# A change to a kernel

A Trainium2 kernel in raw Bass. Each change is traced through the code before it is run; then its result is given, and at the end why.

## The inputs

From the reference program:

~~~python
D_MODEL = 1024
BATCH = 1
SEQ = 1024
DEPTH = 1
DEC_BATCH = 8
DEC_SEQ = 4
PAST_LEN = 8192
PAGE_SIZE = 128
HGRN_KD = 128
HGRN_HEADS = D_MODEL // HGRN_KD
HGRN_VD = D_MODEL // HGRN_HEADS
HGRN_K = HGRN_HEADS * HGRN_KD
HGRN_V = HGRN_HEADS * HGRN_VD
CHUNK = 16
CONV_DIM = D_MODEL
CONV_WIDTH = 31
D_FF = -(-8 * D_MODEL // (3 * 256)) * 256
EPS = 1e-6
IN_SIZES = (HGRN_K, HGRN_K, HGRN_V, HGRN_V, CONV_DIM, CONV_DIM, D_MODEL, D_MODEL)
IN_COLS = sum(IN_SIZES)
IN_SPLITS = tuple(int(s) for s in np.cumsum(IN_SIZES)[:-1])
kernel_name = "hgrn2_conformer_gated_hybrid_step"
_drawn_inputs = setup_inputs
def setup_inputs(seed: int = 0) -> dict:
    key = jax.random.key(seed)
    ks = jax.random.split(key, 24)
    f32 = jnp.float32
    nrm = lambda k, shape, s: jax.random.normal(k, shape, f32) * s
    d = D_MODEL
    return {
        "x_prompt": nrm(ks[0], (BATCH, SEQ, d), 1.0),
        "x_sample": nrm(ks[1], (DEC_BATCH, DEC_SEQ, d), 1.0),
        "state_hgrn": nrm(ks[2], (DEPTH, DEC_BATCH, HGRN_HEADS, HGRN_KD, HGRN_VD), 0.5),
        "state_conv": nrm(ks[3], (DEPTH, DEC_BATCH, CONV_WIDTH - 1, CONV_DIM), 0.5),
        "c_prompt": nrm(ks[4], (BATCH, d), 1.0),
        "c_sample": nrm(ks[5], (DEC_BATCH, d), 1.0),
        "w_ada": nrm(ks[6], (DEPTH, d, 6 * d), 0.5 * d ** -0.5),
        "b_ada": nrm(ks[7], (DEPTH, 6 * d), 0.02),
        "norm_mix_w": 1.0 + nrm(ks[8], (DEPTH, d), 0.02),
        "w_in": nrm(ks[9], (DEPTH, d, IN_COLS), d ** -0.5),
        "b_in": nrm(ks[10], (DEPTH, IN_COLS), 0.02),
        "lb_logits": nrm(ks[11], (DEPTH + 1, HGRN_K), 1.0),
        "hgrn_norm_w": 1.0 + nrm(ks[12], (DEPTH, HGRN_V), 0.02),
        "conv_dw_w": nrm(ks[13], (DEPTH, CONV_WIDTH, CONV_DIM), CONV_WIDTH ** -0.5),
        "conv_dw_b": nrm(ks[14], (DEPTH, CONV_DIM), 0.02),
        "conv_ln_w": 1.0 + nrm(ks[15], (DEPTH, CONV_DIM), 0.02),
        "conv_ln_b": nrm(ks[16], (DEPTH, CONV_DIM), 0.02),
        "w_out": nrm(ks[17], (DEPTH, HGRN_V + CONV_DIM, d), (HGRN_V + CONV_DIM) ** -0.5),
        "norm_ffn_w": 1.0 + nrm(ks[18], (DEPTH, d), 0.02),
        "w_ffn_in": nrm(ks[19], (DEPTH, d, 2 * D_FF), d ** -0.5),
        "w_ffn_out": nrm(ks[20], (DEPTH, D_FF, d), D_FF ** -0.5),
        "norm_final_w": 1.0 + nrm(ks[21], (d,), 0.02),
    }
def setup_inputs(seed=0):
    import zlib
    import numpy as np
    out = dict(_drawn_inputs(seed))
    spreads = {}
    factors = {'norm_mix_w': 2.902,
     'hgrn_norm_w': 8.0,
     'conv_dw_b': 8.0,
     'conv_ln_w': 8.0,
     'conv_ln_b': 8.0,
     'norm_ffn_w': 8.0,
     'norm_final_w': 2.747}
    for name, (base, spread) in spreads.items():
        noise = np.random.default_rng([zlib.crc32(name.encode()), seed]).standard_normal(out[name].shape)
        drawn = base * np.exp(spread * noise) if base else spread * noise
        out[name] = __import__('jax').numpy.asarray(drawn.astype(out[name].dtype))
    for name, factor in factors.items():
        out[name] = (out[name] * factor).astype(out[name].dtype)
    return out
~~~

## The kernel

This version passes the check below. Parts that the changes do not touch are left out, as marked.

~~~python
from contextlib import ExitStack
import concourse.bass as bass
from concourse import mybir
F32, F32R, I32 = mybir.dt.float32, mybir.dt.float32r, mybir.dt.int32
ACT = mybir.ActivationFunctionType
ALU = mybir.AluOpType
ds = bass.ds
P = 128
D = 1024
NJ = D // P
TP = 1024
NS, LS = 8, 4
TS = NS * LS
T = TP + TS
G, GW = 3, T // 3
NC = TP // P
LV = 7
HB = P // 2
TAPS = 31
HIST = TAPS - 1
# ... lines 21 to 23 left out
NF = FF // P
NSEQ = 1 + NS
EPS = 1e-6
SQ, SF, SV, SOG, SA, SB, SGA, SGB = range(8)
ORDER = (SB, SA, SV, SQ, SF, SOG, SGA)
NT = len(ORDER)
SH1, SC1, G1, SH2, SC2, G2 = range(6)
NADA = 4
V_BIN, V_MIX, V_HN, V_DWB, V_LNW, V_LNB, V_FFN, V_FIN = 0, 64, 72, 80, 88, 96, 104, 112
NVA = 120
V_ADA, V_LB0, V_LB1 = NVA, NVA + 48, NVA + 56
NVB = 64
V_DW = NVA + NVB
NDW = TAPS * NJ
NVEC = V_DW + NDW
# ... lines 39 to 42 left out
SLOTS = 4
N_ADA1 = N_LV + 4
ADA_AT = {N_MISC: 0, N_ADA1: 1, N_SATT: 2, N_KTS: 3}
ADA_BACK = {N_ADA1: 0, N_SATT: 1, N_KTS: 2, N_OT2: 3}
ACT_FILLS = (N_VT0, N_VT1, N_KT0, N_KT1, N_O0, N_O1, N_OS)
# ... lines 48 to 54 stand in the diff
           ("rec", N_OS), ("lnr", 2)] + [("rec", n) for n in range(N_KVS0, NFILL)])
# ... lines 56 to 68 left out
TAIL_AT = {f: n for n, f in enumerate((0, 2, 4, 5, 7, 8, 10, 11))}
# ... lines 70 to 80 stand in the diff
M_FIRST = (6, 7, 12, 13, 4, 5, 14, 15, 10, 11, 8, 9, 0, 1, 2, 3)
# ... lines 82 to 84 left out
ROW_PARTS = ((0, 512), (512, 512), (1024, TS))
class Idx:
    def __init__(self, n, i=None, per=0):
        assert per % 2 == 0
        self.n, self.i, self.per = n, i, per
    def __add__(self, m):
        return Idx(self.n + m, self.i, self.per)
    @property
    def v(self):
        return self.n if self.i is None else self.i * self.per + self.n
    @property
    def half(self):
        return self.n // 2 if self.i is None else self.i * (self.per // 2) + self.n // 2
    @property
    def par(self):
        return self.n % 2
def wait(eng, sem, value):
    if isinstance(value, int) and value <= 0:
        return
    eng.wait_ge(sem, value)
# ... lines 105 to 126 left out
        self.eng, self.chain, self.n, self.last, self.met = eng, chain, 0, None, met
    def do(self, ins):
        ins.then_inc(self.chain, 1)
        self.n += 1
        self.last = (self.chain, self.n)
    def tell(self, ins, sem, value):
        ins.then_inc(sem, 1)
        self.last = (sem, value)
    def settle(self):
        if self.last:
            self.eng.wait_ge(*self.last)
# ... lines 138 to 144 left out
        self.n, self.last = 0, None
def program(nc, x_prompt, x_sample, state_hgrn, state_conv, c_prompt, c_sample, w_ada, b_ada, norm_mix_w, w_in, b_in,
# ... lines 147 to 149 left out
    win_v, wada_v, wout_v, wfi_v, wfo_v = (
        w[0].rearrange("(k p) n -> p k n", p=P) for w in (w_in, w_ada, w_out, w_ffn_in, w_ffn_out))
    merged = nc.dram_tensor("merged_scratch", (2 * NJ, P, T), F32, kind="Internal").ap()
    xt_dram = nc.dram_tensor("xt_scratch", (NJ, P, T), F32, kind="Internal").ap()
    hist_dram = nc.dram_tensor("hist_scratch", (NJ, P, NS * HIST), F32, kind="Internal").ap()
    def at(name, shape, dt, offset):
        return nc.alloc_sbuf_tensor_at(name, shape, dt, offset=offset)
# ... lines 157 to 168 left out
    EIGHT = NJ * T * 4
    A1 = 16512
    A2, B1, C1, C2, WR = (A1 + n * EIGHT for n in range(1, 6))
    DD, END = WR + 6 * 4096, nc.sbuf_usable_end
    LOW = (nc.sbuf_base + 31) // 32 * 32
# ... lines 174 to 179 stand in the diff
    h2_hi, h2_lo = at("h2_hi", [P, NJ, T], F32R, A1), at("h2_lo", [P, NJ, T], F32R, A2)
    act_hi, act_lo = at("act_hi", [P, NF, GW], F32R, B1), at("act_lo", [P, NF, GW], F32R, B1 + NF * GW * 4)
    ystage = at("ystage", [P, D], F32, B1 + (2 * NF + 1) * GW * 4)
    w_raw = [at(f"w_raw{i}", [P, 8, P], F32, WR + i * 4096) for i in range(2)]
    w_hi = [at(f"w_hi{i}", [P, 8, P], F32R, WR + (2 + i) * 4096) for i in range(2)]
    w_lo = [at(f"w_lo{i}", [P, 8, P], F32R, WR + (4 + i) * 4096) for i in range(2)]
    d = Place(DD, END)
    ta, tb = d("ta", [P, T]), d("tb", [P, T])
    tab = (ta, tb)
    ysum = d("ysum", [P, T])
    vec = d("vec", [P, NVEC])
    mod = d("mod", [P, 6 * NJ, NSEQ])
    low_place = Place(LOW, A1)
    ct = low_place("ct", [P, NJ, P // 4])
    fold = low_place("fold", [P, NSEQ])
    ident, ones = d("ident", [P, P]), d("ones", [P, 1])
    am = d("am", [P, NJ, NSEQ])
    lbs = d("lbs", [P, 4, NJ])
    ms9, rs9 = d("ms9", [P, NC + 1]), d("rs9", [P, NC + 1])
# ... lines 199 to 221 left out
    eps = low_place("eps", [P, 1])
    mhalf = low_place("mhalf", [P, NC + 1])
    h2buf = low_place("h2buf", [P, GW])
    vblk = at("vblk", [2 * TS, NS // 2, P], F32, r.where["ktok"])
    mbuf = [at(f"mbuf{i}", [P, GW], F32, low_place.where["otok"] + i * GW * 4) for i in range(MBUF)]
# ... lines 227 to 240 stand in the diff
        return ctx.enter_context(nc.semaphore(name))
    def two(name):
        return [sem(f"{name}{i}") for i in range(2)]
    w_loaded = two("w_loaded")
    w_hi_ready, w_split = sem("w_hi_ready"), sem("w_split")
    block_done = sem("block_done")
    z_free = two("z_free")
    fill_done, fill_evac = sem("fill_done"), two("fill_evac")
# ... lines 249 to 258 left out
    vchain, gchain = sem("vchain"), sem("gchain")
# ... lines 260 to 270 stand in the diff
    centred, ln_squared, ln_added, ln_recip = sem("centred"), sem("ln_squared"), sem("ln_added"), sem("ln_recip")
# ... lines 272 to 275 left out
    xr_loaded = [sem(f"xr_loaded{i}") for i in range(2 * G)]
# ... lines 277 to 282 left out
    def zfree(tile):
        return z_free[tile.par], tile.half + 1
# ... lines 285 to 298 left out
    def seqs(ap):
        return ap.rearrange("p (s t) -> p s t", t=LS)
    def per_seq(ap):
        return ap.unsqueeze(2).to_broadcast([P, NS, LS])
# ... lines 303 to 307 left out
            T // 2 + T // 4 + 224, T // 2 + T // 4 + 240)
# ... lines 309 to 316 stand in the diff
        return slice(g * GW, (g + 1) * GW)
# ... lines 318 to 325 left out
    with ctx:
        block = ctx.enter_context(nc.Block())
        @block.sync
        def _(sp):
            def load_block(b, src, n=8):
                wait_apart(sp, met, w_split, b.v if b.i is None and b.n < 2 else (b + (-1)).v)
                sp.dma_start(w_raw[b.par][:, 0:n, :], src).then_inc(w_loaded[b.par], 16)
            sp.dma_start(crow[0:1, :], c_prompt).then_inc(c_loaded, 16)
            sp.dma_start(crow[1:NSEQ, :], c_sample).then_inc(c_loaded, 16)
# ... lines 335 to 351 stand in the diff
                           (V_LNW, conv_ln_w), (V_LNB, conv_ln_b), (V_FFN, norm_ffn_w)):
                rows(row, 0, w[0].rearrange("(r c) -> r c", c=P))
            rows(V_FIN, 0, norm_final_w.rearrange("(r c) -> r c", c=P))
            rows(0, 1, b_ada[0].rearrange("(r c) -> r c", c=P))
            rows(V_LB0 - NVA, 1, lb_logits.rearrange("l (r c) -> (l r) c", c=P))
# ... lines 357 to 384 stand in the diff
                wait_apart(sp, met, *evac(fill))
                sp.dma_start(cv_prompt[0, 0, :, ds(hh.v * P, P)], urow[0:HIST, :]).then_inc(u_stored, 16)
# ... lines 387 to 396 left out
            def load_s0(hh):
                wait(sp, s0_stored, hh.v * 16)
# ... lines 399 to 410 left out
            def recurrence_io(j, hh, f, before, f_before):
# ... lines 412 to 415 left out
                if hh is not None:
# ... lines 417 to 426 left out
                    if j == 6:
# ... lines 428 to 436 stand in the diff
                        if not rec:
# ... lines 438 to 443 left out
            def load_m(c):
                g, m = divmod(c, M2)
                if g:
                    wait(sp, m_split, c - MBUF + 1)
# ... lines 448 to 524 left out
            def store_y(g, c):
                c0, m = CHUNKS[c]
                sp.wait_ge(*evac(Idx(R_Y + R_Y_GRP * g + 2 * c + 3)))
                t0 = g * GW + c0
# ... lines 529 to 551 left out
            sp.wait_ge(y_staged, 16 * (G - 1) * len(CHUNKS))
# ... lines 553 to 558 left out
        @block.tensor
# ... lines 560 to 624 stand in the diff
                for kt in range(n):
                    if before_row is not None:
# ... lines 627 to 631 left out
                    if kt == n - 1:
                        last.then_inc(block_done, 1)
                    for s in range(slots.count(kt)):
# ... lines 635 to 649 stand in the diff
                return transpose(out, in_, ident[0:m, 0:m])
# ... lines 651 to 664 left out
            def rec_fill(n, hh, fill, of):
                def ready(m):
                    pe.wait_ge(operands_ready, hh.v * NREADY + m)
                def read(m):
# ... lines 669 to 741 left out
                elif n == N_KVS0:
                    ready(R_VBLK)
                    both = bank, small(fill + 1)
                    mm(both[0][:, :], ktok_s[0:TS, :], vblk[0:TS, :, :], start=True, stop=True).then_inc(fill_done, 1)
# ... lines 746 to 758 left out
            def token_sums(bank, row, n):
                for c in range(0, n, P):
                    m = min(P, n - c)
# ... lines 762 to 776 stand in the diff
                n = at[0] - (at[0] > LAST_PAUSE)
                at[0] += 1
# ... lines 779 to 786 left out
                if kind == "mu":
                    if m == 0:
                        pe.wait_ge(ysum_ready, NJ)
                    t0, w = ROW_PARTS[m]
# ... lines 791 to 835 left out
            for g in range(G):
# ... lines 837 to 854 left out
                def hidden(kk):
                    return lambda kt: pe.wait_ge(a_ready, NF * g + 8 * kk + kt + 1)
                with pe.Fori(0, NJ // 2) as i:
                    for n in range(2):
                        t = Idx(T_FFN + T_GRP * g + NF + n, i, 2)
                        pe.wait_ge(*zfree(t + (-2)))
# ... lines 861 to 868 left out
        def _(dve):
            V = nc.vector
            st = Steps(dve, vchain, met)
# ... lines 872 to 952 stand in the diff
                dve.wait_ge(w_hi_ready, b.v + 1)
                st.tell(V.tensor_tensor(w_lo[b.par][:, 0:n, :], w_raw[b.par][:, 0:n, :],
                                        w_hi[b.par][:, 0:n, :].bitcast(F32), ALU.subtract), w_split, b.v + 1)
# ... lines 956 to 1110 left out
            def tile_read(j, h, t0):
                t = t0 + j
                kind = ORDER[j]
                if kind == SA:
                    dve.wait_ge(*zfree(t + (-1)))
                    dve.wait_ge(block_done, t.v + 1)
# ... lines 1117 to 1125 left out
                elif kind == SF:
                    dve.wait_ge(*zfree(t))
                    st.do(V.tensor_scalar(f[:, :], ta[:, :], lbcol(1, h.v), lbcol(0, h.v), ALU.mult, ALU.add))
                    st.tell(V.tensor_scalar(k[:, :], ta[:, :], lbcol(2, h.v), lbcol(1, h.v), ALU.mult, ALU.add),
                            fk_ready, h.v + 1)
# ... lines 1131 to 1138 stand in the diff
                        slot = SLOTS * j + s
                        n = fill_in_slot(slot)
                        if n == 0 and rec and h.i is None:
# ... lines 1142 to 1150 stand in the diff
            heads(dve, body, st.restart)
# ... lines 1152 to 1161 left out
            def scale(n):
# ... lines 1163 to 1295 left out
            for g in range(G):
# ... lines 1297 to 1334 left out
                def ffn_out(n, i, last_pass):
# ... lines 1336 to 1352 left out
                    count = j.v + NJ * g + 1
# ... lines 1354 to 1373 left out
        def _(act):
            A = nc.scalar.activation
            def hi(b, n=8):
                act.wait_ge(*loaded(b))
                if not (b.i is None and b.n < 2):
                    act.wait_ge(block_done, (b + (-1)).v)
                A(w_hi[b.par][:, 0:n, :], w_raw[b.par][:, 0:n, :], ACT.Copy).then_inc(w_hi_ready, 1)
            def root(parts, ready):
                for n, (m, cols) in enumerate(parts):
                    last = A(rs9[0:m, cols], ms9[0:m, cols], ACT.Sqrt)
                last.then_inc(ready, 1)
# ... lines 1385 to 1410 stand in the diff
                z, bias = z3(t.par), column(V_BIN + kind * NJ, h.v)
                if kind == SB:
                    wait(act, gate_ready, h.v)
                    A(g3(tb[:, :]), z, ACT.Sigmoid, bias=bias).then_inc(zfree(t)[0], 1)
                elif kind == SV:
                    if before is not None:
                        act.wait_ge(fill_done, (before + N_MISC).v + 1)
                    A(g3(v[:, :]), z, ACT.Identity, bias=bias).then_inc(zfree(t)[0], 1)
                elif kind == SQ:
                    act.wait_ge(u_ready, h.v + 1)
                    A(g3(tb[:, :]), z, ACT.Sigmoid, bias=bias).then_inc(sig_ready, 1)
                elif kind == SF:
                    act.wait_ge(samples_done, h.v + 1)
                    A(g3(ta[:, :]), z, ACT.Sigmoid, bias=bias).then_inc(zfree(t)[0], 1)
                elif kind == SOG:
                    act.wait_ge(*zfree(t + (-2)))
# ... lines 1427 to 1435 left out
            def fill_read(n, hh, fill):
                bank = R[fill.par]
                left, count = evac(fill)
                act.wait_ge(fill_done, fill.v + 1)
                if n in (N_VT0, N_VT1, N_KT0, N_KT1):
                    out, c = (vtok, 4 * (n - N_VT0)) if n < N_LV else (ktok, 4 * (n - N_KT0))
                    A(out[:, c:c + 4, :], bank[:, :].rearrange("p (c n) -> p c n", c=4), ACT.Copy).then_inc(left, 1)
                    return
                out, c, m = (otok_s, 0, 2) if n == N_OS else (otok, 4 * (n - N_O0), 4)
                col = 4 * (n - N_O0)
# ... lines 1446 to 1448 left out
                A(out[:, c:c + m, :], bank[:, 0:m * P].rearrange("p (c n) -> p c n", c=m), ACT.Copy).then_inc(left, 1)
                if n == N_OS:
                    act.wait_ge(o_squared, 3 * hh.v + 3)
                    A(ors[:, :], oss[:, :], ACT.Sqrt, bias=eps[:, :], scale=1.0 / P).then_inc(o_root, 1)
            def scale(hh):
                act.wait_ge(o_recip, hh.v + 1)
                for c in range(NC + 2):
                    own = otok[:, c, :] if c < NC else otok_s[:, c - NC, :]
                    last = A(own, own, ACT.Identity, scale=ors[:, c:c + 1])
# ... lines 1458 to 1464 stand in the diff
                        tile_read(SGA, h + (-1), t0 + (-1), None)
# ... lines 1466 to 1476 left out
            def gate_b(n):
                t = Idx(ZT + n)
                act.wait_ge(block_done, t.n + 1)
# ... lines 1480 to 1605 left out
        def _(pool):
            Q = nc.gpsimd
            st = Steps(pool, gchain, met)
            def low(b):
                pool.wait_ge(w_hi_ready, b.v + 1)
                st.tell(Q.tensor_tensor(w_lo[b.par][:, :, :], w_raw[b.par][:, :, :], w_hi[b.par][:, :, :].bitcast(F32),
                                        ALU.subtract), w_split, b.v + 1)
# ... lines 1613 to 1616 left out
            st.do(Q.memset(ident[:, :], 0.0))
# ... lines 1618 to 1633 stand in the diff
                    st.do(Q.memset(buf, 0.0))
                st.do(Q.memset(S[0:2 * TS, LVB, 0:2 * NS], 1.0))
# ... lines 1636 to 1728 left out
            def root(g):
                pool.wait_ge(*evac(Idx(R_X2 + 2 * g)))
                m = GW - 2 * P
                st.do(Q.tensor_tensor(rs9[:, 0:2], ms9[:, 0:2], mhalf[:, 0:2], ALU.pow))
                st.tell(Q.tensor_tensor(rs9[0:m, 2:3], ms9[0:m, 2:3], mhalf[0:m, 2:3], ALU.pow), x2_recip, g + 1)
# ... lines 1734 to 1776 left out
~~~

## The check

Each version is built for the chip and then run in the instruction-level simulator with its race detector on. The run must end, and the outputs must be finite and agree with the reference within bounds. A version can fail by a data race, a semaphore race, a deadlock, NaN or inf, wrong values, a read of memory that it has not written, or a refusal by the build. The simulator fills memory that was never written with NaN and refuses most reads of bytes that still belong to an earlier tile.

## Change 1, to the kernel above

~~~diff
--- before.py
+++ after.py
@@ -48,7 +48,7 @@
 ADA_COL, BACK_COL = 384, 368
 NREADY = LV + 2
 R_START, R_LEVEL, R_VBLK = 1, 2, LV + 2
-CONV_SLOT = 8
+CONV_SLOT, CONV_SLOT0, TAP_SLOT0 = 8, 14, 12
 REC7 = NFILL * (NJ - 1)
 LAST = ([("rec", n) for n in range(N_LV)] + [("mu", n) for n in range(3)] + [("rec", n) for n in range(N_LV, N_KV0)]
         + [("lnss", 0), ("rec", N_KV0), ("rec", N_KV1), ("lnr", 0), ("rec", N_O0), ("rec", N_O1), ("lnr", 1),
@@ -70,11 +70,10 @@
 STORE_AT = (7, 10, 13)
 PEELED = 14
 CHUNKS = tuple((c * P, min(P, GW - c * P)) for c in range((GW + P - 1) // P))
-P0_C, P0_VEC, P0_X = 0, 1, 2
-P0_HIST = P0_X + 2 * (NC + 1)
-P0_ADA = P0_HIST + 4
-P0_ROWS = P0_ADA + 1
-N0 = P0_ROWS + 3
+N_TURNS = 2 * (NC + 1)
+XN = 8
+WADA = 3
+HIST_SLOT = 2 * SLOTS
 XBUF = 4
 M2 = 2 * NJ
 MBUF = 7
@@ -174,6 +173,7 @@
     h_hi, h_lo = at("h_hi", [P, NJ, T], F32R, A1), at("h_lo", [P, NJ, T], F32R, A2)
     xt = at("xt", [P, NJ, T], F32, B1)
     yb = at("yb", [P, NJ, T], F32, B1)
+    xn, xh = at("xn", [P, XN, D], F32, A1), at("xh", [P, NJ, T], F32, A2)
     m_lo = [at("m_lo_a", [P, NJ, T], F32R, A1), at("m_lo_b", [P, NJ, T], F32R, A2)]
     m_hi = [at("m_hi_a", [P, NJ, T], F32R, C1), at("m_hi_b", [P, NJ, T], F32R, B1)]
     x2 = at("x2", [P, NJ, T], F32, C2)
@@ -227,14 +227,14 @@
     assert MBUF * GW * 4 <= (2 * NC + 4) * P * 4
     murow = at("murow", [P, T], F32, r.where["up"])
     e = Place(C1, WR)
-    ada_w = [e(f"ada_w{i}", [P, 8, 2 * P]) for i in range(2)]
+    crow = e("crow", [NSEQ, D])
+    hrow = e("hrow", [NS // 2 * HIST, 2, D])
+    csig = e("csig", [NSEQ, D])
+    ht = e("ht", [P, NJ, NS * HIST])
+    ada_w = [e(f"ada_w{i}", [P, 2, 8, P]) for i in range(WADA)]
     xrow = [e(f"xrow{i}", [P, D]) for i in range(XBUF)]
-    hrow = e("hrow", [NS // 2 * HIST, 2, D])
-    ht = e("ht", [P, NJ, NS * HIST])
-    crow, csig = e("crow", [NSEQ, D]), e("csig", [NSEQ, D])
     vrow = e("vrow", [P, 4, P])
-    xsq = e("xsq", [P, T])
-    hbuf = (ta, tb, xsq)
+    hbuf = (ta, tb, ysum)
     Z = [ctx.enter_context(nc.psum_tensor(f"Z{i}", [P, G, 512], F32)) for i in range(2)]
     R = [ctx.enter_context(nc.psum_tensor(f"R{i}", [P, 512], F32)) for i in range(2)]
     def sem(name):
@@ -260,11 +260,15 @@
     rows_loaded, c_loaded, hrow_loaded, hist_copied = (
         sem("rows_loaded"), sem("c_loaded"), sem("hrow_loaded"), sem("hist_copied"))
     x_loaded = [sem(f"x_loaded{i}") for i in range(XBUF)]
-    adaw_loaded, adaw_used, adaw_read = two("adaw_loaded"), sem("adaw_used"), sem("adaw_read")
+    adaw_loaded = [sem(f"adaw_loaded{i}") for i in range(WADA)]
+    ada_done, mod_read, am_ready = sem("ada_done"), sem("mod_read"), sem("am_ready")
+    x_turned, x_evac, xn_scaled, xn_turned, xn_evac = (
+        sem("x_turned"), sem("x_evac"), sem("xn_scaled"), sem("xn_turned"), sem("xn_evac"))
+    hist_turned, hist_evac = sem("hist_turned"), sem("hist_evac")
     csig_ready, c_ready, x_squared = (
         sem("csig_ready"), sem("c_ready"), sem("x_squared"))
     p0_done, p0_evac = sem("p0_done"), sem("p0_evac")
-    ms_ready, rms_root, rms_ready = sem("ms_ready"), sem("rms_root"), sem("rms_ready")
+    rms_ready = sem("rms_ready")
     lb_in, lb_exp = sem("lb_in"), sem("lb_exp")
     h_full, h_hi_ready, h_ready = sem("h_full"), sem("h_hi_ready"), sem("h_ready")
     xt_stored, ht_stored = sem("xt_stored"), sem("ht_stored")
@@ -309,8 +313,13 @@
     def totals(l):
         n = (T, T // 2, T // 4, 128, 64, 32, 16, 8)[l]
         return f[:, 0:T] if l == 0 else tot[:, T_AT[l]:T_AT[l] + n]
-    def p0_bank(n):
-        return Z[n // 3 % 2][:, n % 3, :]
+    def tokens(t):
+        return P if t < NC else TS
+    def turn_bank(normed, n):
+        return Z[normed][:, n % 3, :]
+    def turned(tensor, n):
+        t, hf = divmod(n, 2)
+        return tensor[:, 4 * hf:4 * hf + 4, t * P:t * P + tokens(t)]
     def rec7(n):
         return Idx(REC7 + LAST_AT[("rec", n)])
     def group(g):
@@ -335,17 +344,19 @@
             def load_x(t):
                 if t >= XBUF:
                     sp.wait_ge(x_squared, t - XBUF + 1)
-                    sp.wait_ge(p0_done, P0_X + 2 * (t - XBUF + 1))
+                    sp.wait_ge(xn_scaled, t - XBUF + 1)
+                    sp.wait_ge(x_turned, 2 * (t - XBUF + 1))
                 n = P if t < NC else TS
                 src = x_prompt[0, t * P:(t + 1) * P, :] if t < NC else x_sample.rearrange("s t d -> (s t) d")
                 sp.dma_start(xrow[t % XBUF][0:n, :], src).then_inc(x_loaded[t % XBUF], 16)
-            def load_ada_cols(n):
-                if n >= 2:
-                    sp.wait_ge(adaw_used, n - 1)
-                sp.dma_start(ada_w[n % 2][:, :, :], wada_v[:, :, n * 2 * P:(n + 1) * 2 * P]) \
-                    .then_inc(adaw_loaded[n % 2], 16)
-            load_x(0)
-            load_x(1)
+            def load_mod(j):
+                if j >= WADA:
+                    sp.wait_ge(ada_done, j - WADA + 1)
+                for sec in (SH1, SC1):
+                    sp.dma_start(ada_w[j % WADA][:, sec, :, :], wada_v[:, :, sec * D + j * P:sec * D + (j + 1) * P]) \
+                        .then_inc(adaw_loaded[j % WADA], 16)
+            for t in range(XBUF):
+                load_x(t)
             def rows(row, tile, src):
                 sp.dma_start(vrow[row:row + src.shape[0], tile, :], src).then_inc(rows_loaded, 16)
             for row, w in ((V_BIN, b_in), (V_MIX, norm_mix_w), (V_HN, hgrn_norm_w), (V_DWB, conv_dw_b),
@@ -357,28 +368,22 @@
             taps = conv_dw_w[0].rearrange("t (r c) -> (t r) c", c=P)
             for n in range(2):
                 rows(0, 2 + n, taps[n * NDW // 2:(n + 1) * NDW // 2, :])
-            load_ada_cols(0)
-            load_x(2)
-            load_ada_cols(1)
-            load_x(3)
+            load_mod(0)
+            for t in range(XBUF, NC + 1):
+                load_x(t)
+            load_mod(1)
+            for b in range(2):
+                load_block(Idx(b), win_v[:, :, ORDER[b] * D:ORDER[b] * D + P])
+            for j in range(2, NJ):
+                load_mod(j)
             old = state_conv[0].rearrange("(two s) w d -> two (s w) d", two=2)
             for m in range(2):
                 sp.dma_start(hrow[:, m, :], old[m]).then_inc(hrow_loaded, 16)
-            for n in range(2, 8):
-                load_ada_cols(n)
-                if n + 2 <= NC:
-                    load_x(n + 2)
-            for b in range(2):
-                load_block(Idx(b), win_v[:, :, ORDER[b] * D:ORDER[b] * D + P])
+            sp.wait_ge(x_evac, N_TURNS)
+            sp.dma_start(xt_dram.rearrange("j p t -> p j t"), xt[:, :, :]).then_inc(xt_stored, 16)
             sp.dma_start(cv_sample[0, :, 0:HIST - LS, :], state_conv[0, :, LS:HIST, :]).then_inc(hist_copied, 16)
-            sp.wait_ge(p0_evac, P0_ROWS)
-            sp.dma_start(hist_dram.rearrange("j p w -> p j w"), ht[:, :, :]).then_inc(ht_stored, 16)
-            sp.dma_start(xt_dram.rearrange("j p t -> p j t"), xt[:, :, :]).then_inc(xt_stored, 16)
-            sp.wait_ge(ht_stored, 16)
-            sp.wait_ge(xt_stored, 16)
-            sp.wait_ge(x_squared, NC + 1)
+            sp.wait_ge(ada_done, NJ)
             sp.wait_ge(h_ready, NJ)
-            sp.wait_ge(adaw_used, 8)
             def load_ada(hh, p):
                 sp.dma_start(aw[:, :, :], wada_v[:, :, ds(hh.v * P + (G1 + p) * D, P)]).then_inc(ada_loaded, 16)
             def store_urow(hh, fill):
@@ -428,9 +433,13 @@
                         store_state(hh, f + N_KV1)
             def body(h, t0, f, rec):
                 for j in range(NT):
-                    load_block(t0 + j, win_v[:, :, ds(h.v * P + ORDER[j] * D, P)]) if not (
-                        h.i is None and h.n == 0 and j < 2) else None
-                    if j == 1:
+                    first = h.i is None and h.n == 0
+                    load_block(t0 + j, win_v[:, :, ds(h.v * P + ORDER[j] * D, P)]) if not (first and j < 2) else None
+                    if j == (3 if first else 1):
+                        if first:
+                            sp.wait_ge(hist_evac, 4)
+                            sp.dma_start(hist_dram.rearrange("j p w -> p j w"), ht[:, :, :]).then_inc(ht_stored, 16)
+                            sp.wait_ge(ht_stored, 16)
                         wait(sp, conv_done, h.v)
                         sp.dma_start(us[:, :, 0:HIST], hist_dram[ds(h.v, 1), :, :].rearrange(
                             "o p (s w) -> (o p) s w", w=HIST)).then_inc(hist_loaded, 16)
@@ -560,65 +569,78 @@
         def _(pe):
             mm, transpose = nc.tensor.matmul, nc.tensor.transpose
             pe.wait_ge(const_ready, 2)
-            def fill0(n):
-                if n >= 6:
-                    pe.wait_ge(p0_evac, n - 5)
-                return p0_bank(n)
             pe.wait_ge(c_ready, 1)
-            bank = fill0(P0_C)
             for j in range(NJ):
-                last = transpose(bank[:, j * NSEQ:(j + 1) * NSEQ], crow[:, j * P:(j + 1) * P], ident[0:NSEQ, 0:NSEQ])
+                last = transpose(R[0][:, j * NSEQ:(j + 1) * NSEQ], crow[:, j * P:(j + 1) * P], ident[0:NSEQ, 0:NSEQ])
             last.then_inc(p0_done, 1)
-            pe.wait_ge(rows_loaded, 16 * 12)
-            bank, col = fill0(P0_VEC), 0
-            for tile, n in enumerate((NVA, NVB, NDW // 2, NDW // 2)):
-                last = transpose(bank[:, col:col + n], vrow[0:n, tile, :], ident[0:n, 0:n])
-                col += n
-            last.then_inc(p0_done, 1)
-            def ada_cols(n):
-                pe.wait_ge(adaw_loaded[n % 2], 16 * (n // 2 + 1))
-                if n >= 2:
-                    pe.wait_ge(adaw_read, n - 1)
-                for kt in range(NJ):
-                    last = mm(R[n % 2][0:NSEQ, 0:2 * P], ct[:, kt, 0:NSEQ], ada_w[n % 2][:, kt, :],
-                              start=kt == 0, stop=kt == NJ - 1)
-                last.then_inc(adaw_used, 1)
-            pe.wait_ge(p0_evac, P0_C + 1)
+            def vectors():
+                pe.wait_ge(rows_loaded, 16 * 12)
+                col = 0
+                for tile, n in enumerate((NVA, NVB, NDW // 2, NDW // 2)):
+                    last = transpose(R[1][:, col:col + n], vrow[0:n, tile, :], ident[0:n, 0:n])
+                    col += n
+                last.then_inc(p0_done, 1)
+            def turn(t, row, normed, done, read):
+                m = tokens(t)
+                for n in range(2 * t, 2 * t + 2):
+                    wait(pe, read, n - 2)
+                    bank = turn_bank(normed, n)
+                    for j in range(4):
+                        last = transpose(bank[:, j * m:(j + 1) * m], row[0:m, (4 * (n % 2) + j) * P:(4 * (n % 2) + j + 1) * P],
+                                         ident[0:m, 0:m])
+                    last.then_inc(done, 1)
+            def turn_normed(t):
+                pe.wait_ge(xn_scaled, t + 1)
+                turn(t, xn[:, t % XN, :], 1, xn_turned, xn_evac)
             for t in range(NC + 1):
                 pe.wait_ge(x_loaded[t % XBUF], 16 * (t // XBUF + 1))
-                m = P if t < NC else TS
-                for hf in range(2):
-                    bank = fill0(P0_X + 2 * t + hf)
-                    for j in range(4):
-                        last = transpose(bank[:, j * m:(j + 1) * m],
-                                         xrow[t % XBUF][0:m, (4 * hf + j) * P:(4 * hf + j + 1) * P], ident[0:m, 0:m])
-                    last.then_inc(p0_done, 1)
-                if t < 8:
-                    ada_cols(t)
-            pe.wait_ge(hrow_loaded, 32)
-            m = NS // 2 * HIST
-            for n in range(4):
-                bank = fill0(P0_HIST + n)
+                turn(t, xrow[t % XBUF], 0, x_turned, x_evac)
+                if t:
+                    turn_normed(t - 1)
+                if t == 2:
+                    vectors()
+            turn_normed(NC)
+            def conditioning(j):
+                pe.wait_ge(adaw_loaded[j % WADA], 32 * (j // WADA + 1))
+                if j < 2:
+                    pe.wait_ge(p0_evac, 2)
+                wait(pe, mod_read, j - 1)
+                for sec in (SH1, SC1):
+                    for kt in range(NJ):
+                        last = mm(R[j % 2][:, sec * 16:sec * 16 + NSEQ], ada_w[j % WADA][:, sec, kt, :],
+                                  ct[:, kt, 0:NSEQ], start=kt == 0, stop=kt == NJ - 1)
+                last.then_inc(ada_done, 1)
+            def first_tiles():
+                pe.wait_ge(x_evac, N_TURNS)
+                pe.wait_ge(xn_evac, N_TURNS)
+                for j in range(2):
+                    conditioning(j)
+                for kt in range(NJ):
+                    if kt + 2 < NJ:
+                        conditioning(kt + 2)
+                    if kt == 0:
+                        pe.wait_ge(w_split, 2)
+                    pe.wait_ge(h_ready, kt + 1)
+                    for b in range(2):
+                        for m, (w, x) in enumerate(((w_hi[b], h_hi), (w_hi[b], h_lo), (w_lo[b], h_hi))):
+                            for g in range(G):
+                                last = mm(Z[b][:, g, 0:GW], w[:, kt, :], x[:, kt, g * GW:(g + 1) * GW],
+                                          start=kt == 0 and m == 0, stop=kt == NJ - 1 and m == 2)
+                        if kt == NJ - 1:
+                            last.then_inc(block_done, 1)
+            def hist_turn(n):
+                if n == 0:
+                    pe.wait_ge(hrow_loaded, 32)
+                    pe.wait_ge(mod_read, NJ)
+                wait(pe, hist_evac, n - 1)
+                m = NS // 2 * HIST
                 for j in range(2):
                     for row_tile in range(2):
                         c = (2 * j + row_tile) * m
-                        last = transpose(bank[:, c:c + m], hrow[:, row_tile, (2 * n + j) * P:(2 * n + j + 1) * P],
+                        last = transpose(R[n % 2][:, c:c + m], hrow[:, row_tile, (2 * n + j) * P:(2 * n + j + 1) * P],
                                          ident[0:m, 0:m])
-                last.then_inc(p0_done, 1)
-            bank = fill0(P0_ADA)
-            pe.wait_ge(adaw_read, 8)
-            for j in range(2 * NJ):
-                last = transpose(bank[:, j * NSEQ:(j + 1) * NSEQ],
-                                 tab[j // NJ][0:NSEQ, j % NJ * P:(j % NJ + 1) * P], ident[0:NSEQ, 0:NSEQ])
-            last.then_inc(p0_done, 1)
-            pe.wait_ge(rms_ready, 1)
-            for n, (t0, w) in enumerate(ROW_PARTS):
-                bank = fill0(P0_ROWS + n)
-                for c in range(0, w, P):
-                    m = min(P, w - c)
-                    last = mm(bank[:, c:c + m], rs9[0:m, (t0 + c) // P:(t0 + c) // P + 1].to_broadcast([m, P]),
-                              ident[0:m, 0:m], start=True, stop=True)
-                last.then_inc(p0_done, 1)
+                last.then_inc(hist_turned, 1)
+            first_tiles()
             def products(b, outs, n, hi, lo, first, last_block, at_slot=None, slots=(), before_row=None):
                 whi, wlo = w_hi[b.par], w_lo[b.par]
                 pe.wait_ge(w_split, b.v + 1)
@@ -635,15 +657,14 @@
                         at_slot()
             def z_tile(b, at_slot=None, slots=(), before_row=None):
                 t = b
-                if t.i is None and t.n < 2:
-                    pe.wait_ge(p0_evac, N0)
-                else:
-                    pe.wait_ge(*zfree(t + (-2)))
+                pe.wait_ge(*zfree(t + (-2)))
                 products(b, [Z[t.par][:, g, 0:GW] for g in range(G)], NJ,
                          lambda kt, g: h_hi[:, kt, g * GW:(g + 1) * GW], lambda kt, g: h_lo[:, kt, g * GW:(g + 1) * GW],
                          True, True, at_slot, slots, before_row)
             def small(fill):
-                if not (fill.i is None and fill.n < 2):
+                if fill.i is None and fill.n < 2:
+                    pe.wait_ge(hist_evac, 4)
+                else:
                     pe.wait_ge(*evac(fill + (-2)))
                 return R[fill.par]
             def tr(out, in_, m):
@@ -762,15 +783,17 @@
                     last = mm(bank[0:m, c // P:c // P + 1], row[:, c:c + m], ones[:, :], start=True, stop=True)
                 return last
             def body(h, t0, f, rec):
-                at = [0]
+                first = h.i is None and h.n == 0
+                at = [HIST_SLOT if first else 0]
                 def slot():
+                    if first and at[0] < HIST_SLOT + 4:
+                        hist_turn(at[0] - HIST_SLOT)
                     n = fill_in_slot(at[0])
                     if rec and n is not None:
                         rec_fill(n, h + (-1), f + n, lambda m: f + m)
                     at[0] += 1
-                for j in range(NT):
-                    first = h.i is None and h.n == 0 and j == 0
-                    z_tile(t0 + j, slot, (1, 3, 5, 7), (lambda kt: pe.wait_ge(h_ready, kt + 1)) if first else None)
+                for j in range(2 if first else 0, NT):
+                    z_tile(t0 + j, slot, (1, 3, 5, 7))
             heads(pe, body, lambda: None)
             at = [0]
             def last_slot():
@@ -872,81 +895,74 @@
             dve.wait_ge(c_loaded, 32)
             dve.wait_ge(csig_ready, 1)
             st.tell(V.tensor_tensor(crow[:, :], crow[:, :], csig[:, :], ALU.mult), c_ready, 1)
-            def evac0(n, out, in_):
+            def first_evac(n, out, in_):
                 dve.wait_ge(p0_done, n + 1)
                 st.tell(V.tensor_copy(out, in_), p0_evac, n + 1)
-            evac0(P0_C, ct[:, :, 0:NSEQ], p0_bank(P0_C)[:, 0:NJ * NSEQ].rearrange("p (j s) -> p j s", s=NSEQ))
-            evac0(P0_VEC, vec[:, :], p0_bank(P0_VEC)[:, 0:NVEC])
+            first_evac(0, ct[:, :, 0:NSEQ], R[0][:, 0:NJ * NSEQ].rearrange("p (j s) -> p j s", s=NSEQ))
             def scales(sec, w):
                 st.settle()
                 st.do(V.tensor_scalar(am[:, :, :], mod[:, sec * NJ:(sec + 1) * NJ, :], 1.0, None, ALU.add))
                 st.settle()
                 st.do(V.tensor_tensor(am[:, :, :], am[:, :, :], vec[:, w:w + NJ].unsqueeze(2).to_broadcast(
                     [P, NJ, NSEQ]), ALU.mult))
-            l0, l1 = vec[:, V_LB0:V_LB0 + NJ], vec[:, V_LB1:V_LB1 + NJ]
-            st.settle()
-            st.do(V.tensor_tensor(lbs[:, 3, :], l0, l1, ALU.max))
-            st.settle()
-            st.do(V.tensor_tensor(lbs[:, 0, :], l0, lbs[:, 3, :], ALU.subtract))
-            st.tell(V.tensor_tensor(lbs[:, 1, :], l1, lbs[:, 3, :], ALU.subtract), lb_in, 1)
+            def lower_bounds_in():
+                l0, l1 = vec[:, V_LB0:V_LB0 + NJ], vec[:, V_LB1:V_LB1 + NJ]
+                st.settle()
+                st.do(V.tensor_tensor(lbs[:, 3, :], l0, l1, ALU.max))
+                st.settle()
+                st.do(V.tensor_tensor(lbs[:, 0, :], l0, lbs[:, 3, :], ALU.subtract))
+                st.tell(V.tensor_tensor(lbs[:, 1, :], l1, lbs[:, 3, :], ALU.subtract), lb_in, 1)
+            def lower_bounds():
+                dve.wait_ge(lb_exp, 1)
+                st.do(V.tensor_tensor(lbs[:, 3, :], lbs[:, 0, :], lbs[:, 1, :], ALU.add))
+                st.settle()
+                st.do(V.reciprocal(lbs[:, 3, :], lbs[:, 3, :]))
+                st.settle()
+                st.do(V.tensor_tensor(lbs[:, 0, :], lbs[:, 0, :], lbs[:, 3, :], ALU.mult))
+                st.settle()
+                st.do(V.tensor_scalar(lbs[:, 1, :], lbs[:, 0, :], -1.0, 1.0, ALU.mult, ALU.add))
+                st.do(V.tensor_scalar(lbs[:, 2, :], lbs[:, 0, :], 1.0, None, ALU.subtract))
+            def normed_evac(t):
+                for n in range(2 * t, 2 * t + 2):
+                    dve.wait_ge(xn_turned, n + 1)
+                    st.tell(V.tensor_copy(turned(xh, n), turn_bank(1, n)[:, 0:4 * tokens(t)].rearrange(
+                        "p (j t) -> p j t", j=4)), xn_evac, n + 1)
             for t in range(NC + 1):
-                m = P if t < NC else TS
-                for hf in range(2):
-                    n = P0_X + 2 * t + hf
-                    evac0(n, xt[:, 4 * hf:4 * hf + 4, t * P:t * P + m],
-                          p0_bank(n)[:, 0:4 * m].rearrange("p (j t) -> p j t", j=4))
-                if t < 8:
-                    dve.wait_ge(adaw_used, t + 1)
-                    st.tell(V.tensor_copy(tab[t // 4][0:NSEQ, t % 4 * 2 * P:(t % 4 + 1) * 2 * P],
-                                          R[t % 2][0:NSEQ, 0:2 * P]),
-                            adaw_read, t + 1)
-            dve.wait_ge(x_squared, NC + 1)
-            st.do(V.tensor_scalar(ms9[:, 0:NC], ms9[:, 0:NC], 1.0 / D, EPS, ALU.mult, ALU.add))
-            st.tell(V.tensor_scalar(ms9[0:TS, NC:NC + 1], ms9[0:TS, NC:NC + 1], 1.0 / D, EPS, ALU.mult, ALU.add),
-                    ms_ready, 1)
-            for n in range(4):
-                evac0(P0_HIST + n, ht[:, 2 * n:2 * n + 2, :].rearrange("p j w -> p (j w)"),
-                      p0_bank(P0_HIST + n)[:, 0:2 * NS * HIST])
-            dve.wait_ge(p0_done, P0_ADA + 1)
-            st.tell(V.tensor_tensor(mod[:, 0:2 * NJ, :],
-                                    p0_bank(P0_ADA)[:, 0:2 * NJ * NSEQ].rearrange("p (j s) -> p j s", s=NSEQ),
-                                    vec[:, V_ADA:V_ADA + 2 * NJ].unsqueeze(2).to_broadcast([P, 2 * NJ, NSEQ]),
-                                    ALU.add), p0_evac, P0_ADA + 1)
-            scales(SC1, V_MIX)
-            dve.wait_ge(lb_exp, 1)
-            st.do(V.tensor_tensor(lbs[:, 3, :], lbs[:, 0, :], lbs[:, 1, :], ALU.add))
-            st.settle()
-            st.do(V.reciprocal(lbs[:, 3, :], lbs[:, 3, :]))
-            st.settle()
-            st.do(V.tensor_tensor(lbs[:, 0, :], lbs[:, 0, :], lbs[:, 3, :], ALU.mult))
-            st.settle()
-            st.do(V.tensor_scalar(lbs[:, 1, :], lbs[:, 0, :], -1.0, 1.0, ALU.mult, ALU.add))
-            st.do(V.tensor_scalar(lbs[:, 2, :], lbs[:, 0, :], 1.0, None, ALU.subtract))
-            dve.wait_ge(rms_root, 1)
-            st.do(V.reciprocal(rs9[:, 0:NC], rs9[:, 0:NC]))
-            st.tell(V.reciprocal(rs9[0:TS, NC:NC + 1], rs9[0:TS, NC:NC + 1]), rms_ready, 1)
-            for n, (t0, w) in enumerate(ROW_PARTS):
-                evac0(P0_ROWS + n, ysum[:, t0:t0 + w], p0_bank(P0_ROWS + n)[:, 0:w])
-            def modulate(out, x, row, j, shift, t0, t1, full, count):
-                n = min(t1, TP) - t0
-                ins = V.scalar_tensor_tensor(out[:, 0:n], x[:, 0:n], am[:, j, 0:1], row[:, 0:n], ALU.mult, ALU.mult)
-                if t1 <= TP:
-                    st.tell(ins, full, count)
-                    return
-                st.do(ins)
-                s = seqs(out[:, n:n + TS])
-                st.do(V.tensor_tensor(s, seqs(x[:, n:n + TS]), seqs(row[:, n:n + TS]), ALU.mult))
-                st.settle()
-                st.do(V.tensor_tensor(s, s, per_seq(am[:, j, 1:NSEQ]), ALU.mult))
-                st.settle()
-                st.tell(V.tensor_tensor(s, s, per_seq(mod[:, shift * NJ + j, 1:NSEQ]), ALU.add), full, count)
-            st.settle()
+                m = tokens(t)
+                dve.wait_ge(rms_ready, t + 1)
+                wait(dve, xn_turned, 2 * (t - XN + 1))
+                st.tell(V.tensor_scalar(xn[0:m, t % XN, :], xrow[t % XBUF][0:m, :], rs9[0:m, t:t + 1], None, ALU.mult),
+                        xn_scaled, t + 1)
+                if t:
+                    normed_evac(t - 1)
+                if t == 3:
+                    first_evac(1, vec[:, :], R[1][:, 0:NVEC])
+                    lower_bounds_in()
+            normed_evac(NC)
+            lower_bounds()
+            def modulate(j):
+                def add_bias(sec):
+                    return V.tensor_scalar(mod[:, sec * NJ + j, :], R[j % 2][:, sec * 16:sec * 16 + NSEQ],
+                                           vec[:, V_ADA + sec * NJ + j:V_ADA + sec * NJ + j + 1], None, ALU.add)
+                dve.wait_ge(ada_done, j + 1)
+                st.do(add_bias(SH1))
+                st.tell(add_bias(SC1), mod_read, j + 1)
+                st.settle()
+                st.tell(V.tensor_scalar(am[:, j, :], mod[:, SC1 * NJ + j, :], ones[:, :], vec[:, V_MIX + j:V_MIX + j + 1],
+                                        ALU.add, ALU.mult), am_ready, j + 1)
+                st.settle()
+                buf = hbuf[j % 3]
+                st.do(V.tensor_scalar(buf[:, 0:TP], xh[:, j, 0:TP], am[:, j, 0:1], mod[:, SH1 * NJ + j, 0:1],
+                                      ALU.mult, ALU.add))
+                s = seqs(buf[:, TP:T])
+                st.do(V.tensor_tensor(s, seqs(xh[:, j, TP:T]), per_seq(am[:, j, 1:NSEQ]), ALU.mult))
+                st.settle()
+                st.tell(V.tensor_tensor(s, s, per_seq(mod[:, SH1 * NJ + j, 1:NSEQ]), ALU.add), h_full, j + 1)
+                dve.wait_ge(h_hi_ready, j + 1)
+                st.tell(V.tensor_tensor(h_lo[:, j, :], buf[:, 0:T], h_hi[:, j, :].bitcast(F32), ALU.subtract), h_ready,
+                        j + 1)
             for j in range(NJ):
-                wait(dve, h_ready, j - 2)
-                modulate(hbuf[j % 3][:, 0:T], xt[:, j, :], ysum[:, :], j, SH1, 0, T, h_full, j + 1)
-            dve.wait_ge(h_ready, NJ)
-            dve.wait_ge(xt_stored, 16)
-            dve.wait_ge(ht_stored, 16)
+                modulate(j)
             st.do(V.memset(up[:, 0:HIST], 0.0))
             st.restart()
             def low(b, n=8):
@@ -1131,8 +1147,11 @@
             def body(h, t0, fl, rec):
                 taps = iter(range(TAPS))
                 hh = h + (-1)
+                first = h.i is None and h.n == 0
+                conv_at, taps_from = (CONV_SLOT0, TAP_SLOT0) if first else (CONV_SLOT, CONV_SLOT + 1)
                 for j in range(NT):
-                    low(t0 + (j + 1))
+                    if not (first and j == 0):
+                        low(t0 + (j + 1))
                     if j:
                         tile_read(j - 1, h, t0)
                     for s in range(SLOTS):
@@ -1142,9 +1161,16 @@
                             dve.wait_ge(masks_ready, 1)
                         if rec and n is not None:
                             rec_evac(n, hh, fl + n)
-                        if slot == CONV_SLOT:
+                        if first and HIST_SLOT <= slot < HIST_SLOT + 4:
+                            n = slot - HIST_SLOT
+                            dve.wait_ge(hist_turned, n + 1)
+                            st.tell(V.tensor_copy(ht[:, 2 * n:2 * n + 2, :].rearrange("p j w -> p (j w)"),
+                                                  R[n % 2][:, 0:2 * NS * HIST]), hist_evac, n + 1)
+                        if slot == conv_at:
                             conv_samples(h)
-                        elif slot > CONV_SLOT:
+                        if slot >= taps_from:
+                            if first and slot == taps_from:
+                                dve.wait_ge(xt_stored, 16)
                             for tap in (next(taps, None), next(taps, None)):
                                 if tap is not None:
                                     conv_tap(tap, h)
@@ -1385,26 +1411,32 @@
             NINE = ((P, slice(0, NC)), (TS, slice(NC, NC + 1)))
             act.wait_ge(c_loaded, 32)
             A(csig[:, :], crow[:, :], ACT.Sigmoid).then_inc(csig_ready, 1)
+            def turned_evac(t):
+                for n in range(2 * t, 2 * t + 2):
+                    act.wait_ge(x_turned, n + 1)
+                    A(turned(xt, n), turn_bank(0, n)[:, 0:4 * tokens(t)].rearrange("p (j t) -> p j t", j=4),
+                      ACT.Copy).then_inc(x_evac, 1)
             for t in range(NC + 1):
-                m = P if t < NC else TS
+                m = tokens(t)
                 act.wait_ge(x_loaded[t % XBUF], 16 * (t // XBUF + 1))
                 wait(act, x_squared, t)
-                A(xsq[0:m, 0:D], xrow[t % XBUF][0:m, :], ACT.Square, accum_out=ms9[0:m, t:t + 1]).then_inc(x_squared, 1)
-            act.wait_ge(lb_in, 1)
-            A(lbs[:, 0, :], lbs[:, 0, :], ACT.Exp)
-            A(lbs[:, 1, :], lbs[:, 1, :], ACT.Exp).then_inc(lb_exp, 1)
-            act.wait_ge(ms_ready, 1)
-            root(NINE, rms_root)
-            hi(Idx(0))
-            def shift_and_round(buf, n, m, hi_out, col, full, count, ready):
-                act.wait_ge(full, count)
-                bias = mod[:, col, 0:1]
-                A(hi_out[:, 0:n], buf[:, 0:n], ACT.Identity, bias=bias)
-                if m > n:
-                    A(hi_out[:, n:m], buf[:, n:m], ACT.Copy)
-                A(buf[:, 0:n], buf[:, 0:n], ACT.Identity, bias=bias).then_inc(ready, 1)
+                A(ysum[0:m, 0:D], xrow[t % XBUF][0:m, :], ACT.Square, accum_out=ms9[0:m, t:t + 1]).then_inc(x_squared, 1)
+                if t:
+                    turned_evac(t - 1)
+                if t == 5:
+                    act.wait_ge(lb_in, 1)
+                    A(lbs[:, 0, :], lbs[:, 0, :], ACT.Exp)
+                    A(lbs[:, 1, :], lbs[:, 1, :], ACT.Exp).then_inc(lb_exp, 1)
+            turned_evac(NC)
             for j in range(NJ):
-                shift_and_round(hbuf[j % 3], TP, T, h_hi[:, j, :], SH1 * NJ + j, h_full, j + 1, h_hi_ready)
+                act.wait_ge(am_ready, j + 1)
+                A(h_hi[:, j, 0:TP], xh[:, j, 0:TP], ACT.Identity, bias=mod[:, SH1 * NJ + j, 0:1], scale=am[:, j, 0:1])
+                act.wait_ge(h_full, j + 1)
+                A(h_hi[:, j, TP:T], hbuf[j % 3][:, TP:T], ACT.Copy).then_inc(h_hi_ready, 1)
+                if j == 0:
+                    for b in range(2):
+                        hi(Idx(b))
+            A(ms9[:, 0:1], eps[:, :], ACT.Sigmoid)
             def tile_read(kind, h, t, before):
                 if not (t.i is None and t.n < 0):
                     act.wait_ge(block_done, t.v + 1)
@@ -1458,7 +1490,8 @@
                 last.then_inc(o_scaled, 1)
             def body(h, t0, f, rec):
                 for j in range(NT):
-                    hi(t0 + (j + 1))
+                    if not (h.i is None and h.n == 0 and j == 0):
+                        hi(t0 + (j + 1))
                     if j:
                         tile_read(ORDER[j - 1], h, t0 + (j - 1), f if rec else None)
                     elif rec:
@@ -1618,16 +1651,16 @@
             st.settle()
             st.tell(Q.affine_select(out=ident[:, :], in_=ident[:, :], compare_op=ALU.not_equal, fill=1.0, base=0,
                                     pattern=[[-1, P]], channel_multiplier=1), const_ready, 2)
-            low(Idx(0))
-            for j in range(NJ):
-                pool.wait_ge(h_hi_ready, j + 1)
-                st.tell(Q.tensor_tensor(h_lo[:, j, :], hbuf[j % 3][:, 0:T], h_hi[:, j, :].bitcast(F32), ALU.subtract),
-                        h_ready, j + 1)
+            for t in range(NC + 1):
+                m = tokens(t)
+                pool.wait_ge(x_squared, t + 1)
+                st.do(Q.tensor_scalar(ms9[0:m, t:t + 1], ms9[0:m, t:t + 1], 1.0 / D, EPS, ALU.mult, ALU.add))
+                st.settle()
+                st.tell(Q.tensor_tensor(rs9[0:m, t:t + 1], ms9[0:m, t:t + 1], mhalf[0:m, t:t + 1], ALU.pow),
+                        rms_ready, t + 1)
+            for b in range(2):
+                low(Idx(b))
             pool.wait_ge(h_ready, NJ)
-            pool.wait_ge(adaw_used, 8)
-            pool.wait_ge(x_squared, NC + 1)
-            pool.wait_ge(ht_stored, 16)
-            pool.wait_ge(xt_stored, 16)
             st.restart()
             def make_masks():
                 for buf in (att[:, :, :], attc[:, :, :], att_s[:, :], smask[:, :, :].bitcast(F32)):
~~~

### Trace

1. Hunks in diff order.
   - Constants: CONV_SLOT0=14, TAP_SLOT0=12, N_TURNS=18, XN=8, WADA=3, HIST_SLOT=8. The P0_* constants go.
   - xn is placed at A1 (under h_hi) and xh at A2 (under h_lo).
   - The C1..WR area is repacked. xsq goes and hbuf[2] becomes ysum.
   - New semaphores are added; adaw_used, adaw_read, ms_ready and rms_root go.
   - SP: load order, load_mod, xt store, and history store moved to j==3.
   - PE: turns in Z[0]/Z[1], conditioning in R, both first tiles together, history turns at slots 8..11.
   - DVE: xn scaling, xh evacuation, modulate, h_lo, history evacuation, tap slots.
   - ACT: xt evacuation and h_hi from xh. Pool: pow and both low splits.

2. Space. EIGHT = 8*1056*4 = 33792, so C1..WR holds 67584. crow 4096 + hrow 8192 + csig 4096 + ht 7680 + ada_w 3*8192=24576 + xrow 16384 + vrow 2048 = 67072. It fits with 512 left, and every size divides by 32. xn takes 32768 and xh 33792, each within EIGHT.

3. x ring. load_x(4) waits x_squared 1, xn_scaled 1 and x_turned 2, so all three readers of xrow[0] are covered. load_x(8) waits 5, 5 and 10. PE has turned 0..7 by its x_loaded wait at t=8, so there is no cycle. DVE reads xrow after rms_ready, which follows pool's x_squared wait, which follows ACT's x_loaded wait.

4. Turn banks. For n=3, `wait(pe, read, n - 2)` asks for 1, the evacuation of n=0 in bank 0. n=17 asks for 15, the evacuation of n=14 in bank 2. Z[0] has only ACT as reader and Z[1] only DVE, and a bank is never written while it is read. xn slot 0 is rewritten at t=8 after xn_turned 2, both turns of t=0.

5. Does the start stall?
   - vectors() runs at PE t=2 and gives p0_done 2. DVE takes it at t=3 and gives lb_in, which ACT wants at t=5.
   - DVE t=3 first needs xn_turned 6, from PE t=3. That needs x_evac 5, from ACT's t=3 pass. No wait points back.
   - The twelve row loads (7+1+1+1+2) match 16*12.

6. Conditioning.
   - load_mod issues two DMAs per slot, and the wait is 32*(j//3+1): j=0 wants 32, j=3 wants 64, j=7 wants 96 on slot 1. Reload of j=3 waits ada_done 1.
   - R[0] at j=0 waits p0_evac 2, j=2 waits mod_read 1, j=7 waits 6.
   - Two groups share a bank, columns 0:9 and 16:25. The second start clears written-bits of the bank, as the Trainium skill's PSUM page says, but the first group has already finished, so no partial sum is lost. The open Z groups lie in other banks.

7. Block loading. load_block(Idx(1)) passes the value 1 for w_split, while load_mod(2) lies behind it. Can this close a cycle? w_split 1 needs pool low(0), which needs ACT hi(0) after j=0. That needs am_ready 1 and h_full 1, hence ada_done 1. conditioning(0) needs only load_mod(0), issued earlier. PE then waits for load_mod(2) with nothing depending on it. SP proceeds.

8. h_hi over xn: ACT's write follows am_ready 1, then ada_done 1, and PE had waited xn_evac 18 before that. Every xn reader is done.

9. h_lo over xh: DVE writes slice j after `dve.wait_ge(h_hi_ready, j + 1)`. The strict FIFO of ACT puts its xh read before that increment. DVE's own xh reads precede h_full, which ACT waited for. buf is read after the same round trip, so both its parts have landed. ysum as hbuf[2] follows rms_ready 9 and hence the last Square.

10. modulate operands. settle waits mod_read before am is formed and am_ready before am is used. vec was settled at lower_bounds_in. ones and vec are both F32 pointer scalars, one dtype as required. The formula is (1+sc)*w*xn+shift, with rs=(ms/D+eps)^-0.5. h_lo subtracts h_hi from DVE's own sum, so an odd rounding on ACT is absorbed. mhalf and eps are set in left-out lines; mhalf's pow use in root(g) is old.

11. First two tiles. PE waits w_split 2, then h_ready kt+1, and starts each bank at kt=0, m=0. block_done rises to 1, then 2. hi(2) asks block_done 1 and hi(3) asks 2. Low and hi calls for block 1 are skipped in the body on both engines, and PE starts at j=2, so the counts line up. z_tile(2) waits z_free[0] at 1, from ACT's SB read.

12. History. PE slots start at 8 with j=2, as DVE's do. hist_turn(0) waits mod_read 8; turn 2 waits hist_evac 1, and DVE reaches it after low(3). SP has issued load_block(3) before it waits hist_evac 4, so no cycle. us is loaded after ht_stored and conv_samples sits at slot 14, also j=3. Its SP load precedes load_block(4), which low(4) at j=3 does not let DVE pass without. small() waits hist_evac 4 before R is reused.

13. Taps from slot 12 to 27 give 32 places for 31 taps. yb lies on xt, and DVE waits xt_stored at slot 12 before the first tap.

14. Lifetimes past h_ready. The removed waits on ht_stored and xt_stored guarded pool's masks, the memset of up and SP's early loads. ht (C1+16384..24064) and hrow (C1+4096..12288) stay live until j=3. hist_turn(3) even comes after block_done 3. Where up, v, S, att and aw lie is left out, so an overlap cannot be shown. ada_w, xrow, vrow, crow and csig are dead by h_ready 8.

15. The old modulate and shift_and_round had general parameters; calls in left-out lines cannot be seen, and none is printed.

16. Weighing. No printed line fails. The riskiest new access is h_lo written over xh, closed by `dve.wait_ge(h_hi_ready, j + 1)`. The remaining doubt is hrow and ht living into the first head, where an overlap would be a race. The forecast is a pass.

Verdict before the run: it passes the check (chance of passing: 73 in 100).

### Result

The version passed the check. It also gave the right result on a Trainium2 chip.

## Why change 1 passed

A near version deadlocked:

~~~text
DeadlockException: Deadlock detected!
simulate(): machine quiescent with 41 timeline(s) still parked — deadlock:
  core 0 I-10118: parked on SemWait { wait: SyncWait { sync_type: semaphore, id: 102, ant_name: Some("w_hi_ready"), wait_mode: sem_ge_imm, wait_value: Some(4), wait_reg: None }, receive_overhead_ns: 7 }
  core 0 I-13412: parked on SemWait { wait: SyncWait { sync_type: semaphore, id: 101, ant_name: Some("w_loaded1"), wait_mode: sem_ge_imm, wait_value: Some(32), wait_reg: None }, receive_overhead_ns: 4 }
[cut]
~~~

From that version to this one:

~~~diff
--- before.py
+++ after.py
@@ -436,5 +436,5 @@
                     first = h.i is None and h.n == 0
                     load_block(t0 + j, win_v[:, :, ds(h.v * P + ORDER[j] * D, P)]) if not (first and j < 2) else None
-                    if j == (2 if first else 1):
+                    if j == (3 if first else 1):
                         if first:
                             sp.wait_ge(hist_evac, 4)
~~~

The fragile place is where SP waits for the history evacuation among the weight loads of the first head. DVE copies `ht` at slots 8 to 11, inside j=2, but that pass opens with `low(t0 + (j + 1))`. This is low(3), which waits `w_hi_ready` 4. ACT's hi(3) supplies the fourth increment and needs block 3 in `w_raw[1]`, the second load on `w_loaded1`, at 32.

With `if j == (3 if first else 1):` SP issues load_block(3) first and only then waits `sp.wait_ge(hist_evac, 4)`. The circle is open.

The near version had `2 if first else 1`, so SP waited after load_block(2). Block 3 was never issued, ACT stood at `w_loaded1` 32, DVE at `w_hi_ready` 4, and the four evacuations never came. The message prints both values. It names no engine, so the match to hi(3) and low(3) is likely, but the counts fit them. SP's own parked wait is not among the lines shown.

The later place is still early enough. conv_samples moved to slot 14, in j=3, after low(4), and no evacuation up to slot 11 needs block 4. The deciding rule comes from the code: a queue that waits in order must not wait for work that needs a load it has yet to issue.

The trace in hindsight. The forecast was right. Step 12 decided it: "SP has issued load_block(3) before it waits hist_evac 4, so no cycle", with DVE reaching the turns "after low(3)". That is exactly the circle of the near run.

Step 7 is false in "with nothing depending on it": modulate(2) waits `ada_done` 3, which needs load_mod(2). The circle stays open because w_split 1 needs only conditioning(0).

Step 14 left open whether `up`, `v`, `S`, `att` or `aw` overlap the live `ht` and `hrow`; those placements are left out. The clean run with the race detector settles that no such race was met. Step 10 rested on left-out lines for `mhalf` and `eps`, and step 15 for other callers of the old helpers; the pass bears both out.

To carry over. When a wait is moved into a queue that also issues weight loads, list what the awaited engine must pass before its increment, here low(3), and check that every load this needs is issued ahead of the wait.
